# A change to a kernel

A Trainium2 kernel in Tile. Each change is traced through the code before it is run; then its result is given, and at the end why.

## The reference

~~~python
import math
import jax, jax.numpy as jnp
from jax import lax
import numpy as np
D_MODEL = 1024
BATCH = 1
SEQ = 1024
DEPTH = 1
ATTN_HEADS = 8
HEAD_DIM = 64
ATTN_WIDTH = ATTN_HEADS * HEAD_DIM
Q_BLOCK = 128
POOL_WINDOWS = (2, 4, 8, 16)
POOL_GROUPS = len(POOL_WINDOWS)
POOL_WIDTH = D_MODEL - ATTN_WIDTH
POOL_GROUP_DIM = POOL_WIDTH // POOL_GROUPS
IN_WIDTH = 3 * ATTN_WIDTH + ATTN_HEADS + POOL_WIDTH
N_EXPERT_GROUPS = 4
EXPERTS_PER_GROUP = 8
TOP_K_EXPERT = 2
D_EXPERT = 256
N_MOD = 6
EPS = 1e-6
NEG_INF = -1e30
FGATE_BIAS_INIT = 3.0
kernel_name = "hybrid_fox_pool_hmoe_adaln"
def rmsnorm(x, g):
    xf = x.astype(jnp.float32)
    y = xf * lax.rsqrt(jnp.mean(xf * xf, axis=-1, keepdims=True) + EPS)
    return (y * g.astype(jnp.float32)).astype(x.dtype)
def modulate(h, shift, scale):
    return h * (1.0 + scale[:, None, :]) + shift[:, None, :]
def forgetting_attention(q, k, v, log_f):
    B, S, H, dh = q.shape
    nb = S // Q_BLOCK
    qh = q.transpose(0, 2, 1, 3)
    kh = k.transpose(0, 2, 1, 3)
    vh = v.transpose(0, 2, 1, 3)
    F = jnp.cumsum(log_f, axis=1).transpose(0, 2, 1)
    q_blocks = qh.reshape(B, H, nb, Q_BLOCK, dh).transpose(2, 0, 1, 3, 4)
    fq_blocks = F.reshape(B, H, nb, Q_BLOCK).transpose(2, 0, 1, 3)
    starts = jnp.arange(nb, dtype=jnp.int32) * Q_BLOCK
    key_pos = jnp.arange(S, dtype=jnp.int32)
    scale = 1.0 / math.sqrt(dh)
    def one_block(args):
        qb, fqb, start = args
        s = jnp.einsum('bhqd,bhkd->bhqk', qb, kh).astype(jnp.float32) * scale
        s = s + fqb[..., None] - F[:, :, None, :]
        qpos = start + jnp.arange(Q_BLOCK, dtype=jnp.int32)
        causal = key_pos[None, :] <= qpos[:, None]
        s = jnp.where(causal[None, None], s, NEG_INF)
        p = jax.nn.softmax(s, axis=-1).astype(vh.dtype)
        return jnp.einsum('bhqk,bhkd->bhqd', p, vh)
    out = lax.map(one_block, (q_blocks, fq_blocks, starts))
    return out.transpose(1, 0, 3, 2, 4).reshape(B, S, H * dh)
def trailing_mean(cs, w):
    S = cs.shape[1]
    prev = jnp.pad(cs[:, :S - w], ((0, 0), (w, 0), (0, 0)))
    cnt = jnp.minimum(jnp.arange(1, S + 1), w).astype(jnp.float32)
    return (cs - prev) / cnt[None, :, None]
def multiscale_pool(u, w_pool, pool_scale):
    B, S, _ = u.shape
    ug = u.reshape(B, S, POOL_GROUPS, POOL_GROUP_DIM)
    cs = jnp.cumsum(ug.astype(jnp.float32), axis=1)
    pooled = jnp.stack(
        [trailing_mean(cs[:, :, g, :], w) for g, w in enumerate(POOL_WINDOWS)], axis=2)
    diff = (pooled - ug.astype(jnp.float32)).astype(u.dtype)
    mixed = jnp.einsum('bsgc,gcd->bsgd', diff, w_pool)
    return mixed.reshape(B, S, POOL_WIDTH) * pool_scale
def hierarchical_moe(h, w_rg, b_rg, w_re, b_re, w_gate, w_up, w_down):
    lg = jnp.matmul(h, w_rg).astype(jnp.float32) + b_rg
    pg = jax.nn.softmax(lg, axis=-1)
    top_p, top_g = lax.top_k(pg, 1)
    le = jnp.einsum('td,gde->tge', h, w_re).astype(jnp.float32) + b_re
    le_sel = jnp.take_along_axis(le, top_g[:, :, None], axis=1)[:, 0]
    ev, ei = lax.top_k(le_sel, TOP_K_EXPERT)
    ew = jax.nn.softmax(ev, axis=-1)
    e_comb = jnp.sum(jax.nn.one_hot(ei, EXPERTS_PER_GROUP, dtype=jnp.float32) * ew[..., None], axis=1)
    g_comb = jax.nn.one_hot(top_g[:, 0], N_EXPERT_GROUPS, dtype=jnp.float32) * top_p
    comb = (g_comb[:, :, None] * e_comb[:, None, :]).astype(h.dtype)
    y = jnp.zeros_like(h)
    for g in range(N_EXPERT_GROUPS):
        a = jnp.einsum('td,edf->tef', h, w_gate[g])
        b = jnp.einsum('td,edf->tef', h, w_up[g])
        act = jax.nn.silu(a) * b * comb[:, g, :, None]
        y = y + jnp.einsum('tef,efd->td', act, w_down[g])
    return y
def setup_inputs(seed: int = 0) -> dict:
    key = jax.random.key(seed)
    ks = jax.random.split(key, 20)
    f32 = jnp.float32
    D, L = D_MODEL, DEPTH
    G, E, F = N_EXPERT_GROUPS, EXPERTS_PER_GROUP, D_EXPERT
    def nrm(k, shape, scale):
        return jax.random.normal(k, shape, f32) * scale
    return {
        "x": nrm(ks[0], (BATCH, SEQ, D), 1.0),
        "c": nrm(ks[1], (BATCH, D), 1.0),
        "norm_mix_g": 1.0 + nrm(ks[2], (L, D), 0.02),
        "norm_ffn_g": 1.0 + nrm(ks[3], (L, D), 0.02),
        "norm_final_g": 1.0 + nrm(ks[4], (D,), 0.02),
        "w_ada": nrm(ks[5], (L, D, N_MOD * D), 0.5 * D ** -0.5),
        "b_ada": nrm(ks[6], (L, N_MOD * D), 0.02),
        "w_in": nrm(ks[7], (L, D, IN_WIDTH), D ** -0.5),
        "b_fgate": FGATE_BIAS_INIT + nrm(ks[8], (L, ATTN_HEADS), 0.1),
        "w_pool": nrm(ks[9], (L, POOL_GROUPS, POOL_GROUP_DIM, POOL_GROUP_DIM), POOL_GROUP_DIM ** -0.5),
        "pool_scale": 1.0 + nrm(ks[10], (L, POOL_WIDTH), 0.1),
        "w_out": nrm(ks[11], (L, D, D), D ** -0.5),
        "w_router_group": nrm(ks[12], (L, D, G), D ** -0.5),
        "b_router_group": nrm(ks[13], (L, G), 0.01),
        "w_router_expert": nrm(ks[14], (L, G, D, E), D ** -0.5),
        "b_router_expert": nrm(ks[15], (L, G, E), 0.01),
        "w_expert_gate": nrm(ks[16], (L, G, E, D, F), D ** -0.5),
        "w_expert_up": nrm(ks[17], (L, G, E, D, F), D ** -0.5),
        "w_expert_down": nrm(ks[18], (L, G, E, F, D), F ** -0.5),
    }
def reference(x, c, norm_mix_g, norm_ffn_g, norm_final_g, w_ada, b_ada, w_in, b_fgate,
              w_pool, pool_scale, w_out, w_router_group, b_router_group, w_router_expert,
              b_router_expert, w_expert_gate, w_expert_up, w_expert_down):
    B, S, D = x.shape
    split_pts = [ATTN_WIDTH, 2 * ATTN_WIDTH, 3 * ATTN_WIDTH, 3 * ATTN_WIDTH + ATTN_HEADS]
    c_act = jax.nn.silu(c)
    for l in range(DEPTH):
        mod = jnp.matmul(c_act, w_ada[l]) + b_ada[l]
        sh_m, sc_m, gt_m, sh_f, sc_f, gt_f = jnp.split(mod, N_MOD, axis=-1)
        h = modulate(rmsnorm(x, norm_mix_g[l]), sh_m, sc_m)
        proj = jnp.matmul(h, w_in[l])
        q, k, v, f_logit, u = jnp.split(proj, split_pts, axis=-1)
        q = q.reshape(B, S, ATTN_HEADS, HEAD_DIM)
        k = k.reshape(B, S, ATTN_HEADS, HEAD_DIM)
        v = v.reshape(B, S, ATTN_HEADS, HEAD_DIM)
        log_f = jax.nn.log_sigmoid(f_logit.astype(jnp.float32) + b_fgate[l].astype(jnp.float32))
        attn_out = forgetting_attention(q, k, v, log_f)
        pool_out = multiscale_pool(u, w_pool[l], pool_scale[l])
        mix = jnp.matmul(jnp.concatenate([attn_out, pool_out.astype(attn_out.dtype)], axis=-1), w_out[l])
        x = x + gt_m[:, None, :] * mix
        h = modulate(rmsnorm(x, norm_ffn_g[l]), sh_f, sc_f)
        ffn = hierarchical_moe(h.reshape(B * S, D), w_router_group[l], b_router_group[l],
                               w_router_expert[l], b_router_expert[l], w_expert_gate[l],
                               w_expert_up[l], w_expert_down[l])
        x = x + gt_f[:, None, :] * ffn.reshape(B, S, D)
    return rmsnorm(x, norm_final_g)
_drawn_inputs = setup_inputs
def setup_inputs(seed=0):
    import zlib
    import numpy as np
    out = dict(_drawn_inputs(seed))
    spreads = {}
    factors = {'norm_mix_g': 8.0,
     'norm_ffn_g': 5.44,
     'norm_final_g': 2.876,
     'b_fgate': 7.891,
     'b_router_group': 8.0,
     'b_router_expert': 8.0}
    for name, (base, spread) in spreads.items():
        noise = np.random.default_rng([zlib.crc32(name.encode()), seed]).standard_normal(out[name].shape)
        drawn = base * np.exp(spread * noise) if base else spread * noise
        out[name] = __import__('jax').numpy.asarray(drawn.astype(out[name].dtype))
    for name, factor in factors.items():
        out[name] = (out[name] * factor).astype(out[name].dtype)
    return out
~~~

## The kernel

This version passes the check below. Parts that the changes do not touch are left out, as marked.

~~~python
import math
from contextlib import ExitStack
import concourse.bass as bass
import concourse.tile as tile
from concourse import mybir
from concourse.bass import IndirectOffsetOnAxis, ds
from concourse.ap import dram_disjoint_views
from concourse.masks import make_identity
F32 = mybir.dt.float32
F16 = mybir.dt.float16
BF16 = mybir.dt.bfloat16
I32 = mybir.dt.int32
U32 = mybir.dt.uint32
AF = mybir.ActivationFunctionType
OP = mybir.AluOpType
# ... lines 16 to 19 left out
P = 128
S = 1024
D = 1024
KD = D // P
NT = S // P
H = 8
DH = 64
NE = 32
DE = 256
EPS = 1e-6
NEG = -1e30
# ... lines 31 to 37 stand in the diff
p22 p01 c20 m30 p02 x5 p23 c21 o2 h40 Q4 v0 p32 h50 p03 m31 p33 p13 c30 Q5 p24 c31 o3 L h60 p34 h71
x6 p35 p04 x7 p25 p36 p37 p14 p05 w0 p26 p06 v1 Q6 Q7 p07 p27 p15 p16 L R p17 g0 N71 N61 V0 N41 N50
F d d g1 d g2 d d w1 d H00 d g3 d H10 d V1 d d H20 H70 V2 e0 V3 e1 d d d d V4 d d d d e2 d e3 e4 d
# ... lines 41 to 53 left out
mp.3.3 qm040 qe030 mr.3.3 qm050 mp.3.4 mp.3.5 mr.3.4 mr.3.5 ol7 bf mp.3.6 av020 mr.3.6 mp.3.7 ld.0
mr.3.7 mB2 mA3 ho01 qe040 qe050 qm060 qm070 mB3 os6 om000 ho02 qe060 os7 qe070 rs av030 ho03 ld.1
# ... lines 56 to 78 left out
qe272 pq21 om400 ho26 qm300 xg31 ld.2 qe300 rt26 oq31 qm301 na30 qe301 av271 qm302 qm303 av272 bl5
qe302 om401 qe303 ho27 cm4 qm310 qe310 na31 av300 cm5 ce4 ce5 na32 na33 na34 av301 qm311 av302 ro30
qe311 av303 om402 ro31 na35 qm312 qe312 qm313 ho30 qe313 av310 qm320 ld.3 qe320 qm321 rm3 qe321 rt30
av311 qm322 qe322 av312 om403 oe40 av313 rt31 qm323 qe323 av320 om410 oq40 rt32 ho31 xg40 rt33 rt34
rt35 om411 qm330 qm331 av321 om412 qm332 po3 qe330 qe331 av322 qe332 av323 qm333 om413 qe333 rt36
oe41 qm340 av330 ho32 oq41 qe340 av331 pq30 xg41 qm341 qe341 av332 pq31 om500 qm342 qe342 av333 ld.4
qm343 qe343 om501 qm350 na40 na41 av340 ho33 na42 ro40 ro41 qe350 om502 qm351 na43 na44 bl6 qe351
# ... lines 86 to 100 stand in the diff
SSC = 8192.0 / 32.0
EPSC = EPS * 2.0 ** 26
CAP = 100
LASTN = 2
NPIECE = 6
RPIECE = 7
# ... lines 107 to 113 stand in the diff
    dbg = dbg or {}
    x_d = io["x"][0]
    y_out = io["out"][0]
# ... lines 117 to 122 left out
    mod_d = dram.tile([4, D], F32, name="mod_d")
# ... lines 124 to 127 left out
    x1_d = dram.tile([S, D], F32, name="x1_d")
    h2_d = dram.tile([S, D], F32, name="h2_d")
    x1_v = dram_disjoint_views(x1_d, 4)
    y_v = dram_disjoint_views(y_out, LASTN)
    tab_d = dram.tile([(NT + 1) * P, NE], I32, name="tab_d")
    cmb_d = dram.tile([(NT + 1) * P, NE], F32, name="cmb_d")
    const = pool("const", 1)
# ... lines 135 to 138 left out
    def view(kb, shape, dt=F32):
        n = math.prod(shape)
        o = round(kb * 256)
        w = n if dt in (F32, I32) else n // 2
        assert abs(o - kb * 256) < 1e-9 and o + w <= ARENA_KB * 256
        ap = arena[:, o:o + w]
        if dt is not F32:
            ap = ap.bitcast(dt)
        if len(shape) == 2:
            ap = ap.rearrange("p (a b) -> p a b", b=shape[1])
        elif len(shape) == 3:
            ap = ap.rearrange("p (a b c) -> p a b c", b=shape[1], c=shape[2])
        return ap
    cpos = [196.25]
    def cview(shape, dt):
        kb = cpos[0]
        n = math.prod(shape[1:]) * (4 if dt is F32 else 2) / 1024
        cpos[0] += n
        return view(kb, shape[1:], dt)
    class Ring:
        def __init__(self, kbs, shape, dt=F32):
            self.v = [view(kb, shape, dt) for kb in kbs]
            self.i = -1
        def next(self):
            self.i += 1
            return self.v[self.i % len(self.v)]
    def bank(name):
        return psum.tile([P, 512], F32, name=name, tag="ps", bufs=4)
    def bank1(name):
        return psum.tile([P, 512], F32, name=name, tag="pw", bufs=2)
    def bank2(name):
        return psum.tile([P, 512], F32, name=name, tag="po", bufs=2)
    def split_w(wr, wh, wl):
        nc.scalar.activation(wh, wr, AF.Copy, scale=WS)
        nc.vector.scalar_tensor_tensor(wl, wr, WS, wh, op0=OP.mult, op1=OP.subtract)
    def split3(src, n, tag):
# ... lines 175 to 177 left out
        nc.vector.tensor_tensor(r, src, m3[:, 0], op=OP.subtract)
        nc.vector.tensor_copy(m3[:, 1], r)
        nc.vector.tensor_tensor(m3[:, 2], r, m3[:, 1], op=OP.subtract)
        return m3
    def mm3(out, a_hi, a_lo, b_hi, b_lo, first, last):
        nc.tensor.matmul(out, a_hi, b_hi, start=first, stop=False)
        nc.tensor.matmul(out, a_hi, b_lo, start=False, stop=False)
        nc.tensor.matmul(out, a_lo, b_hi, start=False, stop=last)
    def rms_sum(ap_in, junk, ss):
        nc.scalar.activation(junk, ap_in, AF.Square, scale=SSC, accum_out=ss)
    def rms_ops(ss, z, n, tmp=None, pos=False):
# ... lines 189 to 193 left out
        ops = [lambda: v.tensor_scalar(ss, ss, EPSC, None, op0=OP.add),
               lambda: v.tensor_scalar(si, ss.bitcast(I32), 1, None, op0=OP.arith_shift_right),
               lambda: v.tensor_scalar(zi, si, -1.0, float(0x5F3759DF) - (2.0 ** 31 if pos else 0.0),
                                         op0=OP.mult, op1=OP.add)]
# ... lines 198 to 210 left out
    def split_p(wr, wh, wl):
        nc.scalar.activation(wh, wr, AF.Copy, scale=WS)
        nc.scalar.activation(wr, wr, AF.Copy, scale=WS)
# ... lines 214 to 220 left out
    ident = const.tile([P, P], F32, name="ident")
# ... lines 222 to 254 left out
    def load_x(i):
        xt = r_xt.next()
        nc.sync.dma_start(xt, x_d[i * P:(i + 1) * P, :])
        xns[i] = xt
    def scale_x(i, rs, vec):
        xn = r_xn.next()
# ... lines 261 to 317 left out
    def make_h(half, k, vec):
        pt = bank2("ptr")
# ... lines 320 to 322 left out
        nc.scalar.activation(h32, pt, AF.Identity, bias=sh_c[:, k:k + 1], scale=gm_c[:, k:k + 1])
# ... lines 324 to 333 left out
        nc.scalar.activation(hi, ps, AF.Copy, scale=IWS)
        nc.vector.scalar_tensor_tensor(lo, ps, IWS, hi, op0=OP.mult, op1=OP.subtract)
# ... lines 336 to 374 left out
    br_b = const.tile([P, 36], F32, name="br_b")
    toki = const.tile([P, NE], I32, name="toki")
    cslot = const.tile([P, NE], F32, name="cslot")
# ... lines 378 to 429 left out
    def ada_fin():
        c0, accs, bt, gt = ada_q.pop(0)
# ... lines 432 to 506 left out
    def logf_b():
        l3, c3 = lc["l"], lc["c"]
        pf = bank("pf")
# ... lines 510 to 516 left out
    def logf_c():
        f3 = lc["f"]
        ptv = bank("pft").bitcast(F16)[0:64, 0:3 * P].rearrange("p (a b) -> p a b", b=P)
# ... lines 520 to 536 left out
    rcnt = const.tile([P, 16], F32, name="rcnt")
# ... lines 538 to 540 left out
    def pool_add(g):
        w = 2 ** (g + 1)
        cur = uts[g]
        sh = 1
        while sh < w:
            nxt = r_us.next()
            nc.gpsimd.tensor_tensor(nxt[:, sh:], cur[:, sh:], cur[:, :16 + S - sh], op=OP.add)
            nc.gpsimd.memset(nxt[:, 0:sh], 0.0)
            cur = nxt
            sh *= 2
        psums[g] = cur
    def pool_diff(g, half):
        w = 2 ** (g + 1)
        ut, cur = uts[g], psums[g]
        df = r_df.next()
        lo, hi = 16 + half * 512, 16 + (half + 1) * 512
        nc.vector.scalar_tensor_tensor(df, cur[:, lo:hi], 1.0 / w, ut[:, lo:hi], op0=OP.mult, op1=OP.subtract)
        if half == 0:
            nc.vector.tensor_tensor(df[:, 0:w - 1], cur[:, 16:16 + w - 1], rcnt[:, 0:w - 1], op=OP.mult)
            nc.vector.tensor_tensor(df[:, 0:w - 1], df[:, 0:w - 1], ut[:, 16:16 + w - 1], op=OP.subtract)
        dhl[g, half] = (df, r_dh.next(), r_dl.next())
    def pool_split(g, half, part):
        df, dh, dl = dhl[g, half]
        if part:
            nc.vector.tensor_tensor(dl, df, dh, op=OP.subtract)
        else:
            nc.scalar.activation(dh, df, AF.Copy)
    def pool_mix(g, half):
        _, dh, dl = dhl[g, half]
        ps = bank("pm")
        mm3(ps, wpl_h[:, g], wpl_l[:, g], dh, dl, True, True)
        def evac():
            cp = r_cp.next()
            nc.scalar.activation(cp[:, 0], ps, AF.Copy, scale=ps_sc[:, g:g + 1])
            nc.vector.scalar_tensor_tensor(cp[:, 1], ps, ps_sc[:, g:g + 1], cp[:, 0], op0=OP.mult, op1=OP.subtract)
            for x in range(2):
                nc.sync.dma_start(cat_d[half * 4:half * 4 + 4, :, x, g, :].rearrange("i p c -> p i c"),
                                  cp[:, x].rearrange("p (i c) -> p i c", c=P))
        return evac
    Q = [(view(96 + 8 * i, [H, 256], F16), view(100 + 8 * i, [H, 256], F16)) for i in range(2)]
    def fill_q(b):
        q1, q2 = Q[b % 2]
        ts = slice(b * 256, (b + 1) * 256)
# ... lines 584 to 589 left out
    wg_d = io["w_expert_gate"][0].rearrange("g e (p j) f -> (g e) p j f", p=P)
    wu_d = io["w_expert_up"][0].rearrange("g e (p j) f -> (g e) p j f", p=P)
# ... lines 592 to 605 stand in the diff
    wo_l = view(128, [KD, D], F16)
    r_p32 = Ring((0, 2, 4), [512])
# ... lines 608 to 610 left out
    r_wor = Ring((24, 28), [D])
    r_ac = Ring((32, 34, 36, 38), [2, 4, P], F16)
    acs = {}
    w_out = io["w_out"][0].rearrange("(k p) n -> p k n", p=P)
    wos = {}
    def load_wo(k):
        wos[k] = r_wor.next()
        nc.sync.dma_start(wos[k], w_out[:, k])
    def split_wo(k):
        wr = wos[k]
        nc.scalar.activation(wo_h[:, k], wr, AF.Copy, scale=WS)
        nc.vector.scalar_tensor_tensor(wo_l[:, k], wr, WS, wo_h[:, k], op0=OP.mult, op1=OP.subtract)
    def max_steps(i):
        q1, q2 = Q[(i // 2) % 2]
        qs = slice((i % 2) * P, (i % 2 + 1) * P)
# ... lines 626 to 628 left out
        def piece(kh, n, last, hb, h0):
# ... lines 630 to 632 left out
            ps = bank("psn")
# ... lines 634 to 641 left out
            box[kh, h0] = lambda: nc.vector.tensor_reduce(
                mx[:, kh, h0:h0 + hb], ps[:, 0:hb * n].rearrange("p (a b) -> p a b", b=n), axis=AX.X, op=OP.max)
        steps = []
        for kh in range(hf + 1):
            n = min(512, ncol - kh * 512)
            hb = {128: 4, 256: 2}.get(n, 1)
# ... lines 648 to 656 left out
        def fin2():
            ptv = bank("pmt").bitcast(F16)[0:24, 0:P]
# ... lines 659 to 668 left out
    def qk(b, h, kp):
        q1, q2 = Q[b % 2]
        ps = bank("pst")
        diag = kp == b
        kh, kc = kp // 2, (kp % 2) * 256
        for j in range(2):
            qo = 0 if (j == 0 or not diag) else P
            o = ps[:, 256 * j:256 * j + 256 - qo]
            kcs = slice(kc + j * P, kc + (j + 1) * P)
            qs = slice(qo, 256)
# ... lines 679 to 684 left out
    def qk_exp(b, h, kp):
        ps = pss.pop((b, h, kp))
        ncols = 256 + (P if kp == b else 256)
        p32, ph, pl = r_p32.next(), r_ph.next(), r_pl.next()
        nc.scalar.activation(p32[:, :ncols], ps[:, :ncols], AF.Exp, bias=psh_c, scale=0.125)
        nc.scalar.activation(ph[:, :ncols], ps[:, :ncols], AF.Exp, bias=psh_c, scale=0.125)
        (nc.gpsimd if b else nc.vector).tensor_tensor(pl[:, :ncols], p32[:, :ncols], ph[:, :ncols], op=OP.subtract)
        live[b, h, kp] = (ph, pl)
    def av(b, h, kp):
        ph, pl = live.pop((b, h, kp))
        diag = kp == b
        if kp == 0:
            pos[b, h] = bank2("po").rearrange("p (a b) -> p a b", b=256)
        po = pos[b, h]
        for j in range(2):
            kt = 2 * kp + j
            for qt in range(2):
# ... lines 702 to 704 left out
                cs = slice(off, off + P)
# ... lines 706 to 711 left out
    def head_out(b, h):
        if h == 0:
            atts[b] = r_att.next()
# ... lines 715 to 717 left out
        nc.vector.tensor_tensor(atts[b][:, :, h * DH:(h + 1) * DH], po[:, :, 0:DH], rc.broadcast_to([P, 2, DH]),
                                op=OP.mult)
    pcs = {}
    def cat_out(i):
        pt = bank("pct")
        att = atts[i // 2][:, i % 2]
        for k in range(4):
            nc.tensor.transpose(pt[:, k * P:(k + 1) * P], att[:, k * P:(k + 1) * P], ident)
        pcs[i] = pt
    def cat_evac(i):
        pt, att = pcs.pop(i), atts[i // 2][:, i % 2]
        ac = acs[i] = r_ac.next()
        acf = ac.rearrange("p x k c -> p x (k c)")
        nc.scalar.activation(acf[:, 0], pt, AF.Copy)
        nc.vector.tensor_tensor(acf[:, 1], pt, acf[:, 0], op=OP.subtract)
        if "o" in dbg:
            nc.sync.dma_start(dbg["o"][i * P:(i + 1) * P, :], att)
    rowsb = [view(52 + 4 * i, [D]) for i in range(3)]
    gtm_b, shf_b, g2_b = rowsb
    r_cat = Ring((160.25, 162.25), [2, 4, P], F16)
    junk_b = view(164.25, [D], F16)
    hT_h = view(166.25, [KD, P], F16)
    hT_l = view(168.25, [KD, P], F16)
    r_xt2 = Ring((170.25, 174.25), [D])
    r_x1 = Ring((178.25, 182.25), [D])
    r_h2 = Ring((186.25, 190.25), [D])
# ... lines 744 to 749 stand in the diff
        nc.sync.dma_start(cat, cat_d[i])
        xt = r_xt2.next()
        nc.sync.dma_start(xt, x_d[i * P:(i + 1) * P, :])
        tl[i] = dict(cat=cat, xt=xt)
    def out_mm(i, n, seg):
        t = tl[i]
        ns = slice(n * 512, (n + 1) * 512)
# ... lines 757 to 759 left out
        for m in (2 * seg, 2 * seg + 1):
            k = (m + 4) % KD
            a = t["cat"] if k >= 4 else acs[i]
            mm3(ps, a[:, 0, k % 4], a[:, 1, k % 4], wo_h[:, k, ns], wo_l[:, k, ns], m == 0, m == KD - 1)
    def out_evac(i, n):
        t = tl[i]
        if n == 0:
            t["x1"] = r_x1.next()
            t["ss"] = sm.tile([P, 2], F32, name="r_s2")
        x1 = t["x1"]
        ns = slice(n * 512, (n + 1) * 512)
        nc.vector.tensor_tensor(x1[:, ns], t.pop(("ps", n)), gtm_b[:, ns], op=OP.mult)
        eng = nc.vector if i + n >= NT - 2 else nc.gpsimd
        eng.tensor_tensor(x1[:, ns], x1[:, ns], t["xt"][:, ns], op=OP.add)
    def out_sum(i, n):
        t = tl[i]
        x1 = t["x1"]
        ns = slice(n * 512, (n + 1) * 512)
# ... lines 778 to 792 stand in the diff
        rs = sm.tile([P, 1], F32, name="r_z1")
# ... lines 794 to 802 stand in the diff
    def hT(src, q):
        pt = bank("pht").rearrange("p (a b) -> p a b", b=P)
        for j in range(4):
            nc.tensor.transpose(pt[:, j], src(4 * q + j), ident)
# ... lines 807 to 825 stand in the diff
        v = nc.vector
        def t(shape, dt, name):
            return sm.tile(shape, dt, name=name)
        pr = tl[i]["pr"]
# ... lines 830 to 841 left out
        tl[i].update(M=(M1, M2, M))
        ops = [lambda: v.memset(lg[:, 36:40], -3.0e38),
               lambda: v.scalar_tensor_tensor(lg[:, 0:36], pr[:, 0:36], tl[i]["rw"], br_b, op0=OP.mult, op1=OP.add)]
        if "lg" in dbg:
            ops.append(lambda: nc.sync.dma_start(dbg["lg"][i * P:(i + 1) * P, :], lg))
        ops += [lambda: v.max(gm8, lg[:, 32:40]),
# ... lines 848 to 851 left out
                lambda: v.tensor_scalar(ohg, iota32[:, 0:4], gif, 1.0, op0=OP.is_equal, op1=OP.subtract),
                lambda: v.scalar_tensor_tensor(les, ohg.rearrange("p (a b) -> p a b", b=1).broadcast_to([P, 4, 8]), 3.0e38,
                                               lg[:, 0:NE].rearrange("p (a b) -> p a b", b=8),
                                               op0=OP.mult, op1=OP.add),
# ... lines 856 to 862 left out
                lambda: v.tensor_tensor(M, M1, M2, op=OP.add),
                lambda: v.tensor_scalar(dn, ee, 1.0, gs, op0=OP.add, op1=OP.mult)]
# ... lines 865 to 868 left out
    def pos_mm(i):
        M = tl[i]["M"][2]
        pp = tl[i]["pp"] = bank("ppos")
        nc.tensor.matmul(pp[:, 0:NE], ones16, mcum, start=True, stop=False)
        nc.tensor.matmul(pp[:, 0:NE], tri_s, M, start=False, stop=True)
        nc.vector.tensor_tensor(mcum, mcum, M, op=OP.add)
    def pos_ops(i):
        v = nc.vector
        Ms = tl[i]["M"]
        pp = tl[i]["pp"]
# ... lines 879 to 886 left out
    def table(o, r):
        pt = bank("ptab")
        w = math.prod(r.shape[2:])
        for n in range(2 * NT):
            nc.tensor.matmul(pt[:, 0:w], o[:, n], r[:, n], start=n == 0, stop=n == 2 * NT - 1)
        return pt
    ohn = oh.rearrange("p a b c -> p (a b) c")
    Mn = Mall.rearrange("p a b c -> p (a b) c")
    def comb_parts(m, dst):
# ... lines 896 to 898 left out
        for j in range(3):
            nc.vector.tensor_tensor(dst[:, :, j], m, c3[:, j].rearrange("p (a b) -> p a b", b=1)
                                    .broadcast_to([P, 2 * NT, NE]), op=OP.mult)
# ... lines 902 to 983 stand in the diff
                                     in_=src, in_offset=None, bounds_check=S - 1, oob_is_err=False, **kw)
    def ex_y(E, cs, Y=None):
        w = E["w"]
        Y = E["Y"] = (r_Y.next() if Y is None else Y)[0:w]
        for n in range(2):
            ns = slice(n * 512, (n + 1) * 512)
# ... lines 990 to 1006 stand in the diff
            opl[kind, i] = make(i)
        ops = opl[kind, i]
        for f in ops[n * len(ops) // m:(n + 1) * len(ops) // m]:
# ... lines 1010 to 1024 stand in the diff
        nc.tensor.matmul(pcn[:, 0:NE], ones16, mcum, start=True, stop=True)
        nc.vector.tensor_copy(cntf[:, 0:NE], pcn[:, 0:NE])
        nc.vector.tensor_reduce(cntf[:, NE:], cntf[:, 0:NE], axis=AX.X, op=OP.max)
        nc.vector.tensor_scalar(cnti[:, 0:NE + 1], cntf[0:1, :], float(2 * P - 1 - CAP), None, op0=OP.add)
# ... lines 1029 to 1031 left out
    def ex_add(e):
        n = ORD[e]
        ex_scatter(x1_v[n // 8], EX[e]["Y"], toki[:, n:n + 1], compute_op=OP.add)
# ... lines 1035 to 1044 left out
    def spill_unit(dst, c0, c, half):
        ps = proj_t(c0 + c * P, half)
        return lambda: spill(dst, c, half, ps)
    def u_mm(n):
        g, half = divmod(n, 2)
        if half == 0:
            uts[g] = r_ut.next()
# ... lines 1052 to 1054 left out
        evs["Y", n] = lambda: nc.scalar.activation(ut[:, 16 + half * 512:16 + (half + 1) * 512], ps, AF.Copy, scale=IWS)
# ... lines 1056 to 1059 left out
    def load_pool():
        nc.sync.dma_start(wpl_r, io["w_pool"][0].rearrange("g c d -> c g d"))
    def split_pool():
        split_w(wpl_r, wpl_h, wpl_l)
# ... lines 1064 to 1066 left out
    boot = {
        "A": ada_load, "x": load_x, "k": load_k, "v": load_v, "m": ada_vec, "c": ada_cols, "o": ada_mod,
        "q": lambda i: rms_sum(xns[i], junk_a, ss0[:, i:i + 1]),
        "r": lambda: xns.update(rs=rms_solve(ss0, 4)),
        "n": lambda i, v: scale_x(i, xns["rs"], v),
        "s": split_k, "h": lambda k, v: make_h(0, k, v), "p": k_part,
        "Q": lambda i: rms_sum(xns[i], junk_a, ss1[:, i - 4:i - 3]),
        "R": lambda: xns.update(rt=rms_solve(ss1, 4)),
# ... lines 1075 to 1082 left out
        "Ym": u_mm, "Ya": lambda n: evs["Y", n](), "Wl": load_w, "Ws": split_wi,
        "la": logf_a, "lb": logf_b, "lc": logf_c, "pa": pool_add, "pd": pool_diff, "ps": pool_split,
# ... lines 1085 to 1088 left out
        "qm": qk, "qe": qk_exp, "av": av, "ho": head_out, "cm": cat_out, "ce": cat_evac,
        "ld": lambda c: load_chunks(c + 1), "bf": b2_first, "rs": lambda: split_w(wr_r, wr_h, wr_l), "rb": rb_piece,
        "bl": b2_load, "om": out_mm, "oe": out_evac, "oq": out_sum, "xg": x1g,
# ... lines 1092 to 1103 stand in the diff
        a = t[len(name):]
        boot[name](*map(int, a.split(".")[1:] if "." in a else a))
    fo = [SLOTS[(3 * NE + m) % RING] for m in range(RING)]
    x1f = [view(fo[i // 2] + 4 * (i % 2), [D]) for i in range(NT)]
    r_of = Ring([fo[7 + i // 2] + 4 * (i % 2) for i in range(12)], [D])
# ... lines 1109 to 1114 stand in the diff
            nc.sync.dma_start(x1f[i], x1_d[i * P:(i + 1) * P, :])
    def fin_all(items, groups):
# ... lines 1117 to 1120 left out
        for a0, a1, sep, outs in groups:
# ... lines 1122 to 1129 left out
            for n in outs:
                src, ap, out = items[n]
                w = src.shape[0]
                o = r_of.next()[0:w]
                if ap:
                    nc.scalar.activation(src, src, AF.Copy, scale=z[0:w, n:n + 1])
                    nc.gpsimd.tensor_tensor(o, src, gfin_b[0:w], op=OP.mult)
                else:
                    nc.vector.scalar_tensor_tensor(o, src, z[0:w, n:n + 1], gfin_b[0:w], op0=OP.mult, op1=OP.mult)
# ... lines 1139 to 1141 left out
    def rows_load(e):
        n = ORD[e]
        EX[e]["R"] = ex_gather(toki[:, n:n + 1], CAP, RL.get(e, EX[e]["X"]), x1_v[n // 8])[0:CAP]
# ... lines 1145 to 1186 stand in the diff
    fin_all({**tiles, **{NT + i: rows_item(NE - LASTN + i) for i in range(LASTN)}}, FGR)
    nmax = nc.values_load(cnti[0:1, 2 * NE + 1:2 * NE + 2], min_val=0, max_val=NT + 1)
    with tc.If(nmax > 1):
        for e in range(NE - LASTN, NE):
            n = ORD[e]
            ex_scatter(x1_d, EX[e]["Y"], toki[:, n:n + 1])
# ... lines 1193 to 1204 left out
        for b in range(1, NT + 1):
            nc.vector.tensor_scalar(psx, posc.rearrange("p a b -> p (a b)"), float((1 - b) * P - CAP), None, op0=OP.add)
            for n in range(2 * NT):
                nc.vector.tensor_scalar(ohx[:, n], iota_c, psx[:, n:n + 1], None, op0=OP.is_equal)
            pt = table(ohx, rvx)
            nc.vector.tensor_scalar(tbx, pt[:, 0:NE], float(S), None, op0=OP.add)
            nc.sync.dma_start(tab_d[b * P:(b + 1) * P, :], tbx)
            comb_table(ohx, rcx, tcx)
            nc.sync.dma_start(cmb_d[b * P:(b + 1) * P, :], tcx)
# ... lines 1214 to 1220 stand in the diff
                ti = sm.tile([P, 1], I32, name="ti_x")
                nc.sync.dma_start(ti, tab_d[ds(b * P, P), ds(e, 1)])
# ... lines 1223 to 1236 stand in the diff
                ex_scatter(x1_d, E["Y"], ti, compute_op=OP.add)
        fin_load()
        fin_all(tiles, ((0, NT, 0, range(NT)),))
    st.close()
_INS = ["x", "c", "norm_mix_g", "norm_ffn_g", "norm_final_g", "w_ada", "b_ada", "w_in", "b_fgate", "w_pool",
        "pool_scale", "w_out", "w_router_group", "b_router_group", "w_router_expert", "b_router_expert",
        "w_expert_gate", "w_expert_up", "w_expert_down"]
def kernel(**inputs):
# ... lines 1245 to 1248 left out
    arrays, io = {}, {}
    for name in _INS:
        a = np.ascontiguousarray(inputs[name])
        arrays[f"in_{name}"] = a
        io[name] = nc.dram_tensor(f"in_{name}", a.shape, mybir.dt.from_np(a.dtype), kind="ExternalInput").ap()
    io["out"] = nc.dram_tensor("out_y", (1, S, D), F32, kind="ExternalOutput").ap()
    with tile.TileContext(nc) as tc:
        build(nc, tc, io)
    r = run_bass_kernel_spmd(nc, [arrays], core_ids=[0])
    return r.results[0]["out_y"]
~~~

## The check

Each version is built for the chip and then run in the instruction-level simulator with its race detector on. The run must end, and the outputs must be finite and agree with the reference within bounds. A version can fail by a data race, a semaphore race, a deadlock, NaN or inf, wrong values, a read of memory that it has not written, or a refusal by the build. The simulator fills memory that was never written with NaN and refuses most reads of bytes that still belong to an earlier tile. Tile gives a tile its slot at its first write; tiles of one tag take their slots in the order in which the code first writes them, while other ready work may be reordered; a deadlock over slots is found when the kernel is built.

## Change 1, to the kernel above

~~~diff
--- before.py
+++ after.py
@@ -31,7 +31,6 @@
 WS = 256.0
 IWS = 1.0 / WS
 PSHIFT = 14.0 * math.log(2.0)
-GATE = 8
 ORDER = """
 x0 A00 x1 A01 q0 m00 x2 q1 c00 x3 k1 m01 q2 A10 z k3 q3 c01 r o0 s10 A11 n11 n00 k2 n30 n21 m10 h01
 h10 k0 m11 s31 s20 c10 s01 p10 p11 A20 p30 A21 c11 o1 A30 p20 h20 m20 m21 p00 x4 A31 p31 p21 h30 p12
@@ -86,15 +85,12 @@
 na45 av341 av342 qm352 qe352 av343 ho34 qm353 rm4 qe353 av350 ld.5 qm360 qe360 om503 oe50 qm361 rt40
 qe361 om510 rt41 xg50 av351 oq50 av352 rt42 qm362 av353 qe362 rt43 rt44 rt45 ho35 qm363 av360 om511
 qe363 qm370 po4 qe370 om512 qm371 qe371 av361 av362 qm372 qe372 om513 av363 ho36 qm373 qe373 av370
-ld.6 oe51 pq40 av371 rt46 om600 pq41 xg51 av372 oq51 av373 bl7 om601 ho37 cm6 na50 ld.7 cm7 ld.8
-ld.9 ce6 ld.10 na51 ce7 ro50 na52 ro51 na53 na54 na55 om602 om603 rm5 oe60 rt50 oq60 rt51 rt52 xg60
-rt53 xs0001 rt54 xs0011 om610 om611 om612 rt55 om613 oe61 xg61 oq61 xs0101 om700 po5 na60 rt56 na61
-na62 pq50 na63 pq51 om701 na64 om702 ro60 ro61 om703 om710 rm6 xs0111 na65 rt60 oe70 oq70 xg70 rt61
-rt62 rt63 rt64 rt65 om711 om712 om713 oe71 xs0201 rt66 xm1 oq71 xg71 na70 po6 pq60 pq61 na71 gt na72
-xm0 na73 na74 xs1001 ld.11 ro70 ro71 na75 xm2 ld.12 rm7 rt70 rt71 rt72 rt73 rt74 rt75 rt76 po7 pq70
-pq71 tb cp xn0 xn1 xn2 xs0210 pc xs1100 ct ld.13 ld.14 xt00 ld.15 ld.16 xt01 xn3 xt10 xt11 gu00 xn4
-gu01 xs1011 ld.17 ac0 xs1110 xs1200 xs1211 ld.18 ld.19 gu10 at0 xt20 xt21 xn5 xs2000 gu11 dw00 dw01
-xs2100 ey0 sc0 xs2011 xs2110 ac1 xs2200 xs2210 ld.20 ld.21 ld.22
+ld.6 oe51 pq40 av371 rt46 om600 pq41 xg51 av372 oq51 av373 bl7 om601 ho37 cm6 ld.7 cm7 ld.8 ld.9
+ce6 ro50 ce7 ro51 ld.10 ld.11 na50 na51 om602 na52 na53 na54 om603 ld.12 rm5 oe60 oq60 na55 rt50 rt51 rt52 om610
+om611 ro60 rt53 rt54 rt55 om612 om613 oe61 oq61 rt56 om700 om701 xg60 ro61 po5 pq50 pq51 na60 na61 xg61 na62 om702
+om703 na63 rm6 na64 oe70 oq70 na65 rt60 rt61 om710 om711 ro70 rt62 rt63 rt64 rt65 rt66 om712 po6 om713 oe71 oq71 ld.13 ld.14
+ld.15 ld.16 ld.17 ro71 xg70 xg71 pq60 pq61 na70 na71 na72 na73 na74 rm7 na75 ld.18 rt70 rt71 rt72 rt73 rt74 rt75 rt76
+po7 pq70 pq71 ld.19 tb xn0 xn1 cp pc ct gt ld.20 xt00 xt01 xn2
 """.split()
 ARENA_KB = 200.25
 RSN = -1.0
@@ -107,7 +103,7 @@
 FAP = (0, 0, 0, 0, 0, 1, 0, 0)
 FGR = ((0, 2, 1, (0, 1)), (2, 6, 0, (2, 3, 4, 5)), (6, 10, 0, (6, 7, 8, 9)))
 FSQ = (0, 1, 8, 2, 3, 4, 5, 6, 7, 9)
-SLOTS = (40, 24, 96, 64, 72, 80, 88, 104, 0, 8, 16, 32, 56, 48)
+SLOTS = (40, 24, 96, 64, 72, 80, 88, 104, 0, 8, 144, 152, 16, 32, 112, 120, 128, 136, 56, 160.25, 48)
 RING = len(SLOTS)
 ORD = tuple(8 * (n % 4) + n // 4 for n in range(NE))
 def build(nc, tc, io, dbg=None):
@@ -592,14 +588,12 @@
     wd_d = io["w_expert_down"][0].rearrange("g e (j p) d -> (g e) p j d", p=P)
     raw = {}
     nload = [0]
-    def load_chunks(upto, gate=False):
+    def load_chunks(upto):
         while nload[0] < min(upto, 3 * NE):
             c = nload[0]
             nload[0] += 1
             e, w = divmod(c, 3)
             v = view(SLOTS[c % RING], [KD, DE] if w < 2 else [2, D])
-            if gate:
-                nc.gpsimd.memset(v[0:1, 0, 0:1], 0.0)
             nc.sync.dma_start(v, (wg_d, wu_d, wd_d)[w][ORD[e]])
             raw[c] = v
     wo_h = view(112, [KD, D], F16)
@@ -744,6 +738,7 @@
     wr_r = view(194.25, [KD, 36])
     wr_h = cview([P, KD, 36], F16)
     wr_l = cview([P, KD, 36], F16)
+    g2_c = const.tile([P, KD], F32, name="g2_c")
     tl = {}
     def b2_load(i):
         cat = r_cat.next()
@@ -778,15 +773,12 @@
         rms_sum(x1[:, ns], junk_b[:, ns], t["ss"][:, n:n + 1])
         if n == 1:
             nc.sync.dma_start(x1_d[i * P:(i + 1) * P, :], x1)
-    def pj(ap, n):
-        return ap.rearrange("t (p j) -> t p j", p=P)[:, n * 64:(n + 1) * 64]
-    def jp(ap, n):
-        return ap.rearrange("t (j p) -> t p j", p=P)[:, n * 64:(n + 1) * 64]
     def x1g(i, n):
         t = tl[i]
         if n == 0:
             t["h2"] = r_h2.next()
-        nc.vector.tensor_tensor(jp(t["h2"], n), pj(t["x1"], n), pj(g2_b, n), op=OP.mult)
+        ns = slice(n * 512, (n + 1) * 512)
+        nc.vector.tensor_tensor(t["h2"][:, ns], t["x1"][:, ns], g2_b[:, ns], op=OP.mult)
     def norm_ops(i):
         t = tl[i]
         ss = sm.tile([P, 1], F32, name="r_s1")
@@ -794,9 +786,8 @@
         rw = t["rw"] = sm.tile([P, 1], F32, name="r_w1")
         h2, s2 = t["h2"], t["ss"]
         def fin():
-            nc.vector.scalar_tensor_tensor(h2.rearrange("t (j p) -> t p j", p=P), h2.rearrange("t (j p) -> t p j", p=P),
-                                           rs, shf_b.rearrange("t (p j) -> t p j", p=P), op0=OP.mult, op1=OP.add)
-            nc.sync.dma_start(h2_d[i * P:(i + 1) * P, :], h2)
+            nc.vector.scalar_tensor_tensor(h2, h2, rs, shf_b, op0=OP.mult, op1=OP.add)
+            (nc.gpsimd if i == NT - 1 else nc.sync).dma_start(h2_d[i * P:(i + 1) * P, :], h2)
         return [lambda: nc.vector.scalar_tensor_tensor(ss, s2[:, 0:1], EPSC, s2[:, 1:2], op0=OP.add, op1=OP.add)] + \
             rms_ops(ss, rs, 1)[1:] + [
             lambda: nc.vector.tensor_scalar(rw, rs, IWS, None, op0=OP.mult), fin]
@@ -807,19 +798,13 @@
         nc.scalar.activation(hT_h[:, 4 * q:4 * q + 4], pt, AF.Copy)
         nc.vector.tensor_tensor(hT_l[:, 4 * q:4 * q + 4], pt, hT_h[:, 4 * q:4 * q + 4], op=OP.subtract)
     def route_t(i, q):
-        h2 = tl[i]["h2"]
-        hT(lambda j: h2[:, j * P:(j + 1) * P], q)
+        x1 = tl[i]["x1"]
+        hT(lambda j: x1[:, j * P:(j + 1) * P], q)
     def logit_mm():
         pr = bank("prt")
         for k in range(KD):
             mm3(pr[:, 0:36], hT_h[:, k], hT_l[:, k], wr_h[:, k], wr_l[:, k], k == 0, k == KD - 1)
         return pr
-    def route_bias():
-        sv = shf_b.rearrange("t (p j) -> t j p", p=P)
-        for q in range(2):
-            hT(lambda j: sv[:, j], q)
-        pr = logit_mm()
-        nc.vector.scalar_tensor_tensor(br_b, pr[:, 0:36], IWS, br_b, op0=OP.mult, op1=OP.add)
     def route_mm(i):
         tl[i]["pr"] = logit_mm()
     def route_ops(i):
@@ -902,82 +887,56 @@
     def comb_table(o, r, dst):
         pt = table(o, r.rearrange("p a b c -> p a (b c)"))
         nc.vector.tensor_reduce(dst, pt[:, 0:3 * NE].rearrange("p (a b) -> p b a", b=NE), axis=AX.X, op=OP.add)
-        nc.vector.tensor_scalar(dst, dst, IWS / 4096.0, None, op0=OP.mult)
+        nc.vector.tensor_scalar(dst, dst, 1.0 / 4096.0, None, op0=OP.mult)
     def b2_first():
         b2_load(0)
         for sec in range(3):
             nc.sync.dma_start(rowsb[sec], bcast_row(mod_d[sec], D))
         for g in range(4):
             nc.sync.dma_start(wr_r[:, :, g * 8:(g + 1) * 8],
-                              io["w_router_expert"][0, g].rearrange("(p j) e -> p j e", p=P))
-        nc.sync.dma_start(wr_r[:, :, NE:], io["w_router_group"][0].rearrange("(p j) e -> p j e", p=P))
+                              io["w_router_expert"][0, g].rearrange("(k p) e -> p k e", p=P))
+        nc.sync.dma_start(wr_r[:, :, NE:], io["w_router_group"][0].rearrange("(k p) e -> p k e", p=P))
+        nc.sync.dma_start(g2_c, mod_d[2].rearrange("(k p) -> p k", p=P))
         load_chunks(1)
-    r_gh = Ring((152, 128), [KD, 2 * DE], F16)
-    r_gl = Ring((144, 136), [KD, 2 * DE], F16)
-    r_dnh = Ring((120, 160), [2, D], F16)
-    r_dnl = Ring((124, 164), [2, D], F16)
-    r_X = Ring((112, 116, 188), [D])
-    r_xh = Ring((168, 172), [KD, P], F16)
-    r_xl = Ring((170, 174), [KD, P], F16)
-    r_Y = Ring((176, 180, 196.25), [D])
-    gtf_b = view(184, [D])
-    gfin_b = view(188, [D])
-    r_act = Ring((192, 193), [DE])
-    r_ath = Ring((194, 194.5), [2, P], F16)
-    r_atl = Ring((195, 195.5), [2, P], F16)
+    r_act = Ring((168.25, 169.25), [2, P])
+    r_X = Ring((170.25, 174.25), [D])
+    r_xT = Ring((178.25, 182.25), [KD, P])
+    r_Y = Ring((186.25, 190.25), [D])
+    gtf_b = view(194.25, [D])
     def ex_gather(tok_idx, w, Xt, src=h2_d):
         nc.gpsimd.indirect_dma_start(out=Xt[0:w], out_offset=None, in_=src,
                                      in_offset=IndirectOffsetOnAxis(ap=tok_idx[0:w], axis=0),
                                      bounds_check=S - 1, oob_is_err=False)
         return Xt
-    def ex_split(E, w, part, f=split_w):
-        ks = slice(4 * part, 4 * part + 4)
-        if w < 2:
-            if w == 0 and part == 0:
-                E["gh"], E["gl"] = r_gh.next(), r_gl.next()
-            fs_ = slice(w * DE, (w + 1) * DE)
-            f(E["raw"](w)[:, ks], E["gh"][:, ks, fs_], E["gl"][:, ks, fs_])
-        else:
-            if part == 0:
-                E["dh"], E["dl"] = r_dnh.next(), r_dnl.next()
-            f(E["raw"](2)[:, part], E["dh"][:, part], E["dl"][:, part])
     def ex_xt(E, q):
         if q == 0:
-            E["xh"], E["xl"] = r_xh.next(), r_xl.next()
-        xh, xl, Xt, w = E["xh"], E["xl"], E["X"], E["w"]
+            E["xT"] = r_xT.next()
+        w = E["w"]
+        Xv = E["X"].rearrange("t (p j) -> t j p", p=P)
         pt = bank("pxt").rearrange("p (a b) -> p a b", b=P)
         for j in range(4):
-            nc.tensor.transpose(pt[:, j, 0:w], Xt[0:w, (4 * q + j) * P:(4 * q + j + 1) * P], ident[0:w, 0:w])
-        h, l = (a[:, 4 * q:4 * q + 4, 0:w] for a in (xh, xl))
-        nc.scalar.activation(h, pt[:, :, 0:w], AF.Copy)
-        nc.vector.tensor_tensor(l, pt[:, :, 0:w], h, op=OP.subtract)
+            nc.tensor.transpose(pt[:, j, 0:w], Xv[0:w, 4 * q + j], ident[0:w, 0:w])
+        nc.scalar.activation(E["xT"][:, 4 * q:4 * q + 4, 0:w], pt[:, :, 0:w], AF.Copy)
     def ex_gu(E, part):
         if part == 0:
-            E["pg"] = bank2("pg")
+            E["pg"] = bank2("pg").rearrange("p (a b) -> p a b", b=P)
         w = E["w"]
-        for k in range(4 * part, 4 * part + 4):
-            mm3(E["pg"][0:w], E["xh"][:, k, 0:w], E["xl"][:, k, 0:w], E["gh"][:, k], E["gl"][:, k], k == 0, k == KD - 1)
-    def ex_act(E):
+        for c in range(2):
+            for k in range(KD):
+                nc.tensor.matmul(E["pg"][:, 2 * part + c, 0:w], E["raw"](part)[:, k, c * P:(c + 1) * P],
+                                 E["xT"][:, k, 0:w], start=k == 0, stop=k == KD - 1)
+    def ex_act(E, part):
         w = E["w"]
-        act = r_act.next()[0:w]
-        nc.scalar.activation(act, E["pg"][0:w, 0:DE], AF.Silu, scale=IWS)
-        nc.vector.scalar_tensor_tensor(act, E["pg"][0:w, DE:], IWS, act, op0=OP.mult, op1=OP.mult)
-        E["act"] = act
-    def ex_at(E):
-        w = E["w"]
-        pa = bank("pa").rearrange("p (a b) -> p a b", b=P)
-        for j in range(2):
-            nc.tensor.transpose(pa[:, j, 0:w], E["act"][:, j * P:(j + 1) * P], ident[0:w, 0:w])
-        ath, atl = r_ath.next()[:, :, 0:w], r_atl.next()[:, :, 0:w]
-        nc.scalar.activation(ath, pa[:, 0:2, 0:w], AF.Copy)
-        nc.vector.tensor_tensor(atl, pa[:, 0:2, 0:w], ath, op=OP.subtract)
-        E["at"] = (ath, atl)
+        if part == 0:
+            E["act"] = r_act.next()
+            nc.scalar.activation(E["act"][:, :, 0:w], E["pg"][:, 0:2, 0:w], AF.Silu)
+        else:
+            nc.vector.tensor_tensor(E["act"][:, :, 0:w], E["act"][:, :, 0:w], E["pg"][:, 2:4, 0:w], op=OP.mult)
     def ex_down(E, n):
-        ath, atl = E["at"]
         ns = slice(n * 512, (n + 1) * 512)
         py = E["py", n] = bank1("py")[0:E["w"]]
         for j in range(2):
-            mm3(py, ath[:, j], atl[:, j], E["dh"][:, j, ns], E["dl"][:, j, ns], j == 0, j == 1)
+            nc.tensor.matmul(py, E["act"][:, j, 0:E["w"]], E["raw"](2)[:, j, ns], start=j == 0, stop=j == 1)
     def ex_scatter(dst, src, tok_idx, **kw):
         w = src.shape[0]
         nc.gpsimd.indirect_dma_start(out=dst, out_offset=IndirectOffsetOnAxis(ap=tok_idx[0:w], axis=0),
@@ -990,17 +949,12 @@
             nc.vector.scalar_tensor_tensor(Y[:, ns], E["py", n], cs[0:w], gtf_b[0:w, ns], op0=OP.mult, op1=OP.mult)
         return Y
     EX = {}
-    PARTS = [(0, 0), (1, 0), (0, 1), (1, 1), (2, 0), (2, 1)]
     def ex_raw(e):
         EX[e] = dict(w=CAP, raw=lambda w: raw[3 * e + w])
     def ex_new(e):
         if e not in EX:
             ex_raw(e)
         EX[e]["X"] = ex_gather(toki[:, ORD[e]:ORD[e] + 1], CAP, r_X.next())
-    def sp_parts(e, parts):
-        if e < NE:
-            for w, p in parts:
-                ex_split(EX[e], w, p, split_p if (w, p) == (2, 1) else split_w)
     opl = {}
     def piece(make, kind, i, n, m):
         if n == 0:
@@ -1010,15 +964,17 @@
             f()
     def rb_piece(n):
         if n < 2:
-            sv = shf_b.rearrange("t (p j) -> t j p", p=P)
-            hT(lambda j: sv[:, j], n)
+            hT(lambda j: shf_b[:, j * P:(j + 1) * P], n)
         else:
             pr = logit_mm()
             nc.vector.scalar_tensor_tensor(br_b, pr[:, 0:36], IWS, br_b, op0=OP.mult, op1=OP.add)
+            nc.vector.tensor_tensor(wr_r, wr_r, g2_c.rearrange("p (k a) -> p k a", a=1).broadcast_to([P, KD, 36]),
+                                    op=OP.mult)
+            split_w(wr_r, wr_h, wr_l)
     def tok_table():
         pt = table(ohn, rv.rearrange("p a b c -> p (a b) c"))
         nc.vector.tensor_scalar(toki, pt[:, 0:NE], float(S), None, op0=OP.add)
-    rvc = view(176, [2 * NT, 3, NE], F16)
+    rvc = view(186.25, [2 * NT, 3, NE], F16)
     cnti = const.tile([1, 2 * (NE + 1)], I32, name="cnti")
     def counts():
         pcn = bank("pcn")
@@ -1092,12 +1048,9 @@
         "na": lambda i, n: piece(norm_ops, "n", i, n, NPIECE), "ro": route_t, "rm": route_mm,
         "rt": lambda i, n: piece(route_ops, "r", i, n, RPIECE), "po": pos_mm,
         "pq": lambda i, n: piece(pos_ops, "p", i, n, 2),
-        "xs": lambda e, w, p, v: ex_split(EX[e], w, p, (split_w, split_p)[v]), "xn": ex_new,
-        "xm": lambda i: nc.gpsimd.memset(r_X.v[i], 0.0), "xt": lambda e, q: ex_xt(EX[e], q),
+        "xn": ex_new, "xt": lambda e, q: ex_xt(EX[e], q),
         "tb": tok_table, "cp": lambda: comb_parts(Mn, rvc), "ct": lambda: comb_table(ohn, rvc, cslot),
         "dz": drip_all, "gt": lambda: nc.gpsimd.dma_start(gtf_b, bcast_row(mod_d[3], D)), "pc": counts,
-        "gu": lambda e, p: ex_gu(EX[e], p), "at": lambda e: ex_at(EX[e]), "dw": lambda e, n: ex_down(EX[e], n),
-        "ac": lambda e: ex_act(EX[e]), "ey": lambda e: ex_y(EX[e], cslot[:, ORD[e]:ORD[e] + 1]), "sc": ex_add,
     }
     for t in ORDER:
         name = t.rstrip("0123456789.")
@@ -1109,6 +1062,7 @@
     junk_f = view(fo[6], [D], F16)
     RL = {NE - 4 + i: view(fo[4] + 4 * i, [D]) for i in range(2)}
     YL = {NE - 4 + i: view(fo[5] + 4 * i, [D]) for i in range(2) if LASTN >= 4 - i}
+    gfin_b = view(fo[6] + 4, [D])
     fcol = [view(fo[6] + 2 + n / 16, [NT + LASTN], F32 if n < 3 else I32) for n in range(4)]
     def fin_load():
         for i in range(NT):
@@ -1145,42 +1099,32 @@
     def rows_item(e):
         n = ORD[e]
         return EX[e]["Y"], 0, lambda o: ex_scatter(y_v[e % LASTN], o, toki[:, n:n + 1])
-    for e in range(2, NE + 1):
-        E = EX.get(e)
-        if E:
-            ex_gu(E, 0)
-        if e > 0:
-            ex_at(EX[e - 1])
+    for e in range(NE):
+        E = EX[e]
+        n = ORD[e]
+        ex_gu(E, 0)
+        ex_act(E, 0)
+        ex_gu(E, 1)
         if e + 1 < NE:
             ex_xt(EX[e + 1], 0)
             ex_xt(EX[e + 1], 1)
-        if e + 4 < NE:
-            ex_new(e + 4)
+        ex_act(E, 1)
+        if e + 3 < NE:
+            ex_new(e + 3)
         if NE - LASTN <= e + 1 < NE:
             rows_load(e + 1)
-        if e > 0:
-            ex_down(EX[e - 1], 0)
-            ex_down(EX[e - 1], 1)
-        if e > 0:
-            sp_parts(e + 1, PARTS[0:2])
-        if E:
-            ex_gu(E, 1)
-        if e > 0:
-            n = ORD[e - 1]
-            Y = ex_y(EX[e - 1], cslot[:, n:n + 1], YL.get(e - 1))
-            if e - 1 < NE - LASTN:
-                ex_add(e - 1)
-            else:
-                nc.gpsimd.tensor_tensor(Y, Y, EX[e - 1]["R"], op=OP.add)
-        sp_parts(e + 1, PARTS[2:4])
-        if E:
-            ex_act(E)
-        sp_parts(e + 1, PARTS[4:6])
-        gate = e >= GATE
-        load_chunks(3 * (e + 1) + 3 + RING - 3 * gate, gate)
-        if e == NE - 2:
+        load_chunks(3 * e + 2 + RING)
+        ex_down(E, 0)
+        ex_down(E, 1)
+        Y = ex_y(E, cslot[:, n:n + 1], YL.get(e))
+        if e < NE - LASTN:
+            ex_add(e)
+        else:
+            nc.vector.tensor_tensor(Y, Y, E["R"], op=OP.add)
+        load_chunks(3 * e + 3 + RING)
+        if e == NE - LASTN - 2:
             nc.sync.dma_start(gfin_b, bcast_row(io["norm_final_g"], D))
-        if e == NE - LASTN:
+        if e == NE - LASTN - 1:
             nc.vector.memset(fcol[0][:, NT:], 0.0)
             fin_load()
     tiles = {i: tile_item(i) for i in range(NT)}
@@ -1214,7 +1158,7 @@
         with tc.For_i(0, NE, 1) as e:
             nb = nc.values_load(cnti[0:1, ds(e + (NE + 1), 1)], min_val=0, max_val=NT + 1)
             with tc.For_i(1, nb, 1) as b:
-                g, u, d = (view(kb, sh) for kb, sh in ((fo[4], [KD, DE]), (fo[5], [KD, DE]), (fo[6], [2, D])))
+                g, u, d = (view(kb, sh) for kb, sh in ((fo[13], [KD, DE]), (fo[14], [KD, DE]), (fo[15], [2, D])))
                 nc.sync.dma_start(g, wg_d[ds(e, 1)].rearrange("a p j f -> (a p) j f"))
                 nc.sync.dma_start(u, wu_d[ds(e, 1)].rearrange("a p j f -> (a p) j f"))
                 nc.sync.dma_start(d, wd_d[ds(e, 1)].rearrange("a p j f -> (a p) j f"))
@@ -1223,14 +1167,12 @@
                 ci = sm.tile([P, 1], F32, name="ci_x")
                 nc.sync.dma_start(ci, cmb_d[ds(b * P, P), ds(e, 1)])
                 E = dict(w=P, raw=lambda w, t=(g, u, d): t[w], X=ex_gather(ti, P, r_X.v[0]))
-                for w, p in PARTS:
-                    ex_split(E, w, p)
                 ex_xt(E, 0)
                 ex_xt(E, 1)
                 ex_gu(E, 0)
                 ex_gu(E, 1)
-                ex_act(E)
-                ex_at(E)
+                ex_act(E, 0)
+                ex_act(E, 1)
                 ex_down(E, 0)
                 ex_down(E, 1)
                 ex_y(E, ci)
~~~

### Trace

1. Hunks in order.
 - `GATE` is removed. The tail of `ORDER` is rewritten: `xs`, `xm`, `gu`, `at`, `dw`, `ac`, `ey`, `sc` tokens, `ld.21` and `ld.22` go, and `ld.10` to `ld.20` move.
 - `SLOTS` grows from 14 to 21 slots of 8 KiB.
 - `load_chunks` loses its gating memset.
 - `g2_c` is a new [128, 8] const tile.
 - `x1g` and `fin` store h2 in natural column order. The last h2 store goes on gpsimd.
 - `route_t` transposes x1. `rb_piece(2)` multiplies `wr_r` by `g2_c` and splits it again.
 - `comb_table` drops IWS.
 - The expert views are replaced: act, X, xT, Y, gtf. `rvc` moves to 186.25.
 - Expert matmuls run in fp32 straight from `raw`.
 - `gfin_b` moves to `fo[6] + 4`. The loop is rewritten to start at e = 0. The overflow path uses `fo[13..15]`.

2. Arena map, KiB. Slots cover 0 to 160, plus 160.25 to 168.25. `r_act` has two of 1 KiB (2*128*4), 168.25 to 170.25. `r_X` is 170.25 to 178.25, `r_xT` (8*128*4 = 4 KiB each) 178.25 to 186.25, `r_Y` 186.25 to 194.25, `gtf_b` 194.25 to 198.25. The top is below 200.25, and the new views do not overlap each other. `rvc` takes 16*3*32*2 = 3 KiB inside `r_Y.v[0]`. `ct` reads it before the first `ex_y`.

3. Does a load clobber something that a later line reads?
 - `ld.10` and `ld.11` (144, 152) follow `av373`, `ho37` and `ce7`; what lay there is in left-out lines, but attention is finished.
 - `ld.12` (16) follows `ce7`. The earlier version loaded 16 before `ce7`.
 - `ld.13` (32, under `r_ac`) follows `om713`.
 - `ld.14` to `ld.17` (112 to 144, under `wo_h`, `wo_l`) also follow `om713`.
 - `ld.18` (56 to 64, under `shf_b`, `g2_b`) follows `xg71` and `na75`, whose `fin` is the last reader of `shf_b`.
 - `ld.19` (160.25, under `r_cat`, `junk_b`, `hT_h`) follows `rm7`.
 - `ld.20` (48, with `gtm_b` above 52) follows `oe71` and `ct`.
 Each overwrite stands after the last printed reader.

4. Does `gtf_b` overwrite live cviews at 196.25? `gt` stands after `rt76`, `tb`, `cp`, `pc` and `ct`. The earlier Y slot at 196.25 took that whole area during the expert loop, so nothing needed later can live there. `wr_r` was last used in `rb_piece(2)`.

5. Tail order, tile 6: `oe60`, `ro60` (columns 0 to 511), `oe61`, `oq61`, `xg60`, `ro61`, `na60`, `na61`, `xg61`, then `rm6`, `na65`, `rt60`. Norm piece 0 finds both sums and `t["h2"]`, and `rw` exists before `rt60`. Tile 7: `ro70` after `rm6`, `ro71` after `oe71`, `xg70 xg71`, `na70`..`rm7 na75`, `rt70`. Tile 5: `na55` before `rt50`, and `rm5` before `ro60`. x1 slots: `oe70` takes the slot of tile 5, read last by `ro51`. h2 slots: `xg70` follows `na55`.

6. Can the four banks of tag `ps` lock up? At `ro50` the holders are `pct` of 7 and the transpose: two. Around `rm6` it is `pr`. From `po6` on they are `ppos` and, once `oe71` is past, the transient of `ro71`. At most two at these points. `po` holds one `pg` and `pw` holds two `py`, freed by `ex_y`.

7. Router algebra. `pr` = x1 · (256 · wr · g2), and `rw` = rs/256, so the product equals rs·x1·g2·wr. The bias comes from `shf_b` through the unscaled split, before `wr_r` is multiplied. Both sides now use `(k p)`, and `g2_c` has the same order from `mod_d[2]`, the source of `g2_b`. This needs `rb2` before `rm0`. Their tokens are in left-out lines; `rs` is shown early, near `om000`. The broadcast gives [128, 8, 36], equal to `wr_r`.

8. Expert algebra. Weights put d = p*8 + j on (p, j). `Xv` is `t (p j) -> t j p`, so transpose j puts d = p*8 + j on partition p. h2 is now natural, so they match. `pg[:, 2*part + c]` holds f = c*128 + partition, tokens in columns. `wd_d` is `(j p)`, f = j*128 + p, matching `E["act"][:, j]`. No 256 factor remains, hence 1/4096.

9. Four groups share the `pg` bank. The Trainium skill's PSUM page says a first matmul clears the written-bits of the whole bank, not the data. Each (part, c) group ends its eight matmuls before the next starts, so no partial sum loses its bits. ScalarE reads `pg[:, 0:2]` while TensorE is due to write 2:4 of the same bank. Tile orders two engines on one bank. Part 1's product has one PSUM input. Outputs are 100 columns at offset 128 and 512 for `py`: one bank each.

10. Rings in the loop. `xn0`, `xn1`, `xt00 xt01`, then `xn2` into slot 0. At e = 0, X1 is transposed, then `ex_new(3)` fills slot 1. At e = 15, xT of 16 goes to slot 0 after expert 14's use, and X18 goes over X16, just transposed. At e = 29, `rows_load(30)` writes X slot 0 after `ex_xt(EX[30])`. At e = 30, `rows_load(31)` takes slot 1. Y30 and Y31 occupy both Y slots to the end.

11. Chunks. At e = 0 `load_chunks(23)` puts 21, 22 over 0, 1, after both `ex_gu`. After the downs, 23 goes over 2. At general e the limit 3e+23 overwrites at most 3e+1. At e = 31 all 96 are loaded.

12. The removed `xm` memsets: gather rows out of bounds are not written. Would X hold NaN? 170.25 to 178.25 was `r_xt2`, filled with all 128 rows of finite x. Those rows yield finite results, and their scatter index is out of bounds. The memset is no longer needed.

13. Ending. 96 mod 21 = 12, so `fo` = 16, 32, 112, 120, 128, 136, 56, 160.25, 48, ... . `x1f` uses the slots of chunks 75 to 78, dead after expert 26. `gfin_b` at 60 to 64 lies in chunk 81's slot, read at e = 27 and loaded at e = 28. `junk_f` 56 to 58 and `fcol` 58 up stay clear. `fin_load` at e = 29 follows the scatter of expert 29. Overflow weights at 72, 80, 88 are dead chunks; the views of `ohx` and others are left out.

14. Weighing. No fault was met. The riskiest access is the gather into X without a memset, closed by `nc.sync.dma_start(xt, x_d[...])` into the same bytes. What remains open is the unseen place of `rb2`, the unseen overflow views, and 32 more const bytes. The forecast is that the version should pass.

Verdict before the run: it passes the check (chance of passing: 77 in 100).

### Result

The version passed the check. It also gave the right result on a Trainium2 chip.

## Why change 1 passed

A near version produced NaN or inf:

~~~text
NonfiniteError: the PE array's copy of I-5474's weights has 244 nan elements, 1.4892578125%
~~~

From that version to this one:

~~~diff
--- before.py
+++ after.py
@@ -87,9 +87,9 @@
 qe363 qm370 po4 qe370 om512 qm371 qe371 av361 av362 qm372 qe372 om513 av363 ho36 qm373 qe373 av370
 ld.6 oe51 pq40 av371 rt46 om600 pq41 xg51 av372 oq51 av373 bl7 om601 ho37 cm6 ld.7 cm7 ld.8 ld.9
-ce6 ro50 ce7 ro51 ld.10 ld.11 na50 na51 om602 na52 na53 na54 om603 ld.12 ld.13 rm5 oe60 oq60 na55 rt50 rt51 rt52 om610
+ce6 ro50 ce7 ro51 ld.10 ld.11 na50 na51 om602 na52 na53 na54 om603 ld.12 rm5 oe60 oq60 na55 rt50 rt51 rt52 om610
 om611 ro60 rt53 rt54 rt55 om612 om613 oe61 oq61 rt56 om700 om701 xg60 ro61 po5 pq50 pq51 na60 na61 xg61 na62 om702
-om703 na63 rm6 na64 oe70 oq70 na65 rt60 rt61 om710 om711 ro70 rt62 rt63 rt64 rt65 rt66 om712 po6 om713 oe71 oq71 ld.14
+om703 na63 rm6 na64 oe70 oq70 na65 rt60 rt61 om710 om711 ro70 rt62 rt63 rt64 rt65 rt66 om712 po6 om713 oe71 oq71 ld.13 ld.14
 ld.15 ld.16 ld.17 ro71 xg70 xg71 pq60 pq61 na70 na71 na72 na73 na74 rm7 na75 ld.18 rt70 rt71 rt72 rt73 rt74 rt75 rt76
-po7 pq70 pq71 ld.19 tb xn0 xn1 cp pc gt ld.20 ct xt00 xt01 xn2
+po7 pq70 pq71 ld.19 tb xn0 xn1 cp pc ct gt ld.20 xt00 xt01 xn2
 """.split()
 ARENA_KB = 200.25
@@ -888,5 +888,5 @@
         pt = table(o, r.rearrange("p a b c -> p a (b c)"))
         nc.vector.tensor_reduce(dst, pt[:, 0:3 * NE].rearrange("p (a b) -> p b a", b=NE), axis=AX.X, op=OP.add)
-        nc.vector.tensor_scalar(dst, dst, IWS / 4096.0, None, op0=OP.mult)
+        nc.vector.tensor_scalar(dst, dst, 1.0 / 4096.0, None, op0=OP.mult)
     def b2_first():
         b2_load(0)
~~~

The easiest break is a weight load placed too early in `ORDER`. `SLOTS[13]` is 32, so `ld.13` fills 32 to 40 KiB, exactly the four 2 KiB slots of `r_ac = Ring((32, 34, 36, 38), [2, 4, P], F16)`. `out_mm` reads `acs[i]` there for segments 2 and 3 (`a = t["cat"] if k >= 4 else acs[i]`) as the stationary operand. In this version `ld.13` stands after `om713`, the last such read.

The near version had `ld.13` after `om603`, with `om612`, `om613`, `om702`, `om703`, `om712` and `om713` still to come. Dependencies follow code order, so those matmuls took fp32 expert weights as F16. The message says that the PE's copy of the weights held 244 NaN; 244 of 128*128 = 16384 is 1.4892578125%. Arbitrary low halves of fp32 words read as F16 would give about half of 1/32, or 1.56%. The message does not name the matmul; `om612`, the first in code order, is likely.

The near version's `IWS / 4096.0` would make the expert term 256 times too small, a finite error. `gt` (194.25 to 198.25) before `ct` misses `rvc` (186.25 to 189.25). Whether `ld.20` before `ct` hurt is not shown. None of these three was run alone. The deciding rule, last reader before overwrite of a shared view, comes from the code.

The trace in hindsight. The forecast was right. Step 3 decided it: "`ld.13` (32, under `r_ac`) follows `om713`" is a line that the near version breaks. Step 8 rightly closed the scale with 1/4096. Step 14 ranked the gather without a memset as riskiest, while the near run points at the load over `r_ac`. Steps 3 (144 to 160 KiB), 7 (place of `rb2`) and 13 (overflow views) rested on left-out lines. The pass settles, for the tested input, the 144 to 160 loads, `rb2` and the const space. The overflow path under `tc.If(nmax > 1)` is not shown to have run.

To carry over. When an issue list or slot ring for prefetched weights is rewritten, map each load token to its bytes and check that it stands after the last reader of every older view there, including later segments of the same matmul group.
